# A change to a kernel

A Trainium2 kernel in Tile. Each change is traced through the code before it is run; then its result is given, and at the end why.

## The inputs

From the reference program:

~~~python
D_MODEL = 1024
BATCH = 1
SEQ = 512
DEPTH = 2
GRID_W = 64
CTX_LEN = 256
N_BRANCH = 4
BRANCH_W = 512
Q_BLOCK = 128
ROPE_THETA = 10000.0
NEG_INF = -1e30
LN_EPS = 1e-5
RMS_EPS = 1e-6
MLA_HEADS = 8
MLA_Q_RANK = 256
MLA_KV_RANK = 128
MLA_NOPE = 64
MLA_ROPE = 32
MLA_V = 64
MLA_SCALE = (MLA_NOPE + MLA_ROPE) ** -0.5
RWKV_HEADS = 8
RWKV_HEAD = 64
RWKV_W = RWKV_HEADS * RWKV_HEAD
RWKV_W_LORA = 64
RWKV_A_LORA = 64
RWKV_G_LORA = 128
RWKV_GN_EPS = 64e-5
GQA_HEADS = 8
GQA_KV_HEADS = 2
GQA_HEAD = 64
GQA_SCALE = GQA_HEAD ** -0.5
WIN_HEADS = 8
WIN_KV_HEADS = 2
WIN_HEAD = 64
WINDOW = 128
WIN_SCALE = WIN_HEAD ** -0.5
PEER_HEADS = 8
PEER_N_KEYS = 128
PEER_EXPERTS = PEER_N_KEYS * PEER_N_KEYS
PEER_TOPK = 16
PEER_DQ = 128
PEER_BLOCK = 128
DEEPNORM_ALPHA = (2 * DEPTH) ** 0.25
DEEPNORM_BETA = (8 * DEPTH) ** -0.25
MLA_IN = MLA_Q_RANK + MLA_KV_RANK + MLA_ROPE
RWKV_IN = 3 * RWKV_W + 2 * RWKV_W_LORA + 2 * RWKV_A_LORA + RWKV_G_LORA
GATE_IN = N_BRANCH * D_MODEL
~~~

The reference program's inputs, by name, type and shape:

~~~text
x: float32 [1, 512, 1024]
c: float32 [1, 1024]
ctx: float32 [1, 256, 1024]
c_ctx: float32 [1024]
ada_w: float32 [2, 1024, 6144]
ada_b: float32 [2, 6144]
w_in: float32 [2, 1024, 7968]
mla_q_norm: float32 [2, 256]
mla_kv_norm: float32 [2, 128]
mla_w_uq: float32 [2, 256, 768]
mla_w_ukv: float32 [2, 128, 1024]
rwkv_mu: float32 [2, 2, 1920]
rwkv_w0: float32 [2, 2, 512]
rwkv_w2: float32 [2, 2, 64, 512]
rwkv_a0: float32 [2, 2, 512]
rwkv_a2: float32 [2, 2, 64, 512]
rwkv_g2: float32 [2, 128, 512]
rwkv_k_k: float32 [2, 512]
rwkv_k_a: float32 [2, 512]
rwkv_r_k: float32 [2, 8, 64]
rwkv_ln_g: float32 [2, 512]
rwkv_ln_b: float32 [2, 512]
gqa_q_norm: float32 [2, 64]
gqa_k_norm: float32 [2, 64]
win_sink: float32 [2, 8]
w_branch: float32 [2, 4, 512, 1024]
w_out: float32 [2, 1024, 1024]
ln1_g: float32 [2, 1024]
ln1_b: float32 [2, 1024]
peer_wq: float32 [2, 1024, 1024]
peer_keys: float32 [2, 8, 2, 128, 64]
peer_u: float32 [2, 16384, 1024]
peer_v: float32 [2, 16384, 1024]
ln2_g: float32 [2, 1024]
ln2_b: float32 [2, 1024]
~~~

## The kernel

This version passes the check below. Parts that the changes do not touch are left out, as marked.

~~~python
import math
from contextlib import ExitStack
import concourse.bass as bass
import concourse.tile as tile
from concourse import mybir
from concourse._compat import with_exitstack
F32 = mybir.dt.float32
F32R = mybir.dt.float32r
BF = mybir.dt.bfloat16
U32 = mybir.dt.uint32
AF = mybir.ActivationFunctionType
OP = mybir.AluOpType
AX = mybir.AxisListType
PSUM = bass.MemoryType.PSUM
DRAM = bass.MemoryType.DRAM
P = 128
D = 1024
DC = 8
TL = 512
TC = 256
T = TL + TC
# ... lines 22 to 32 left out
NE = 128
GT = 32
GATHER = (1, 1)
LAG = 24
# ... lines 37 to 41 left out
C_ID, C_ONE, C_IND, C_GMF, C_GMB, C_WMP, C_WMN, C_IOTA, C_SMF = [i * 128 for i in range(9)]
# ... lines 43 to 52 left out
def tile_backbone(ctx: ExitStack, tc: tile.TileContext, I, out, taps=None, upto=99):
    nc = tc.nc
    sy, ac, ve, gp, pe = nc.sync, nc.scalar, nc.vector, nc.gpsimd, nc.tensor
    cnt = [0]
    def nm(s):
        cnt[0] += 1
        return f"{s}_{cnt[0]}"
# ... lines 60 to 64 left out
        if taps is not None and name in taps:
# ... lines 66 to 83 left out
    iota = cst[:, C_IOTA:C_IOTA + P]
# ... lines 85 to 115 left out
    gdr = dram.tile([24, P, NE, GT], F32, name="gdr")
    ascr = dram.tile([NE, P, T], F32, name="ascr")
# ... lines 118 to 124 left out
    def split(pool, src, shape, tag, bufs=None, heng=None, leng=None):
        kw = {} if bufs is None else {"bufs": bufs}
        H = pool.tile(shape, F32R, name=nm(tag + "H"), tag=tag + "H", **kw)
        L = pool.tile(shape, F32R, name=nm(tag + "L"), tag=tag + "L", **kw)
        splitH(heng or ac, H, src)
        (leng or ve).tensor_tensor(L, src, H.bitcast(F32), op=OP.subtract)
        return H, L
    def mm_acc(outs, lhs, rhs, nk):
        for k in range(nk):
            lH, lL = lhs(k)
            rH, rL = rhs(k)
            for a, (lw, rw) in enumerate(((lH, rH), (lH, rL), (lL, rH))):
                for o, lo, hi in outs:
                    pe.matmul(o, lw, rw[:, lo:hi], start=(k == 0 and a == 0), stop=(k == nk - 1 and a == 2))
    def c3(x):
        return x.rearrange("p (c t) -> p c t", t=CH)
    def tr(o, i, n=P):
        pe.transpose(o, i, ident[:n, :n])
    wp = ctx.enter_context(tp(name="wp", bufs=2))
    def view(t, shape):
        if len(shape) == 2:
            return t[:, :shape[1]]
        return t[:, :shape[1] * shape[2]].rearrange("p (a b) -> p a b", b=shape[2])
    def wraw(src, shape, ring=None, bufs=None):
        raw = view((ring or wp).tile([P, 1024], F32, name=nm("wr"), tag="wr", bufs=bufs), shape)
# ... lines 150 to 152 left out
    def wtile(src, shape, pool=None, ring=None):
        pool = pool or wp
        raw = wraw(src, shape, ring)
        H = view(pool.tile([P, 1024], F32R, name=nm("wH"), tag="wH"), shape)
        L = view(pool.tile([P, 1024], F32R, name=nm("wL"), tag="wL"), shape)
        with tc.high_priority():
            ac.copy(H, raw)
            lsplit[0] = ve.tensor_tensor(L, raw, H.bitcast(F32), op=OP.subtract)
        return H, L
    lsplit = [None]
    sc32 = cons.tile([P, DC, 32], F32, name="sc32")
    ve.memset(sc32, 0.0)
    def ada_round(l, r, ps, sb, ring=None):
# ... lines 166 to 176 left out
        pt = ps.tile([P, 512], F32, name="pl")
# ... lines 178 to 191 left out
        ps = es.enter_context(tp(name="adaps", bufs=2, space=PSUM))
# ... lines 193 to 200 left out
        sl, sc = ExitStack(), ExitStack()
        pl = sl.enter_context(tp(name=f"xlat{l}", bufs=1, side="right"))
        pc = sc.enter_context(tp(name=f"xctx{l}", bufs=1, side="right"))
        return sl, sc, [[p.tile([P, DC, n], F32R, name=nm("X")) for _ in range(2)] for p, n in ((pl, TL), (pc, TC))]
    xlat, xctx, X = xtiles(0)
    for l in range(DEPTH):
        last = l == DEPTH - 1
        TN = TL if last else T
        NB = TN // P
        src_x = I["xc"] if l == 0 else xscr
        (XLH, XLL), (XCH, XCL) = X
        with xlat:
            T3B = 12
            with xctx, ExitStack() as e1:
# ... lines 215 to 244 left out
                with ExitStack() as er:
# ... lines 246 to 259 left out
                    def feature(f, m):
                        W = wload(I["w_rwkv"][l, f], [P, DC, P])
                        pw = psw.tile([P, 1024], F32, name="pw")
# ... lines 263 to 277 left out
                        pw = psw.tile([P, 1024], F32, name="pw")
# ... lines 279 to 353 left out
                        pb = psw.tile([P, 1024], F32, name="pw")
# ... lines 355 to 360 left out
                        pv = psw.tile([P, 1024], F32, name="pw")
# ... lines 362 to 373 left out
                    for hp in range(4):
# ... lines 375 to 384 left out
                        late = [lambda v=v, hp=hp: values(hp, v), prepare(hp, r, k, v, kk, rt)]
# ... lines 386 to 424 left out
                def rope(dst, x, b, nh, hd):
# ... lines 426 to 432 left out
                    t4 = t2.rearrange("p h (i two) -> p h i two", two=2)
# ... lines 434 to 437 left out
                def latent(nat):
                    st = s1.tile([P, 6, 2], F32, name="mst")
# ... lines 440 to 464 left out
                def heads(br, nat):
                    ac.dma_start(vscr[br], nat[:, :, 640:768])
                    if br == 0:
                        st = s1.tile([P, 6, 10], F32, name="gst")
# ... lines 469 to 487 left out
                        pw = psw.tile([P, 1024], F32, name="pw")
# ... lines 489 to 497 left out
                def gate_chunk(f, lat, cx, pp, dst):
                    W = wload(I["w_gate"][l, f], [P, DC, P])
                    pw = pp.tile([P, 1024], F32, name="pw")
# ... lines 501 to 529 left out
            with ExitStack() as e2:
                rw = e2.enter_context(tp(name=f"rw{l}", bufs=1))
                psw = e2.enter_context(tp(name=f"s2w{l}", bufs=2, space=PSUM))
                psg = e2.enter_context(tp(name=f"s2g{l}", bufs=1, space=PSUM))
# ... lines 534 to 538 left out
                NDb = rw.tile([P, 32, 32], F32, name="ND")
# ... lines 540 to 548 left out
                class Halves:
# ... lines 550 to 555 left out
                    def load(self, rows, src, first):
                        t = self.t[(0 if first else 1) ^ self.d][rows]
                        if self.d:
                            sy.dma_start(t, src(6, 12) if first else src(0, 6))
                        elif first:
                            sy.dma_start(t[:, 0:4], src(8, 12))
                            sy.dma_start(t[:, 4:6], src(0, 2))
                        else:
                            sy.dma_start(t, src(2, 8))
# ... lines 565 to 576 left out
                def rwkv_pair(hp, loaded):
                    AR, BK, UV = loaded
                    PCs = [pcs[:, hp, d, :] for d in range(2)]
                    X = rw.tile([P, 32, 32], F32, name=nm("X"), tag="X", bufs=1)
# ... lines 581 to 583 left out
                    for d in range(2):
                        for q in (range(3), (2, 1, 0))[d]:
                            pg = psw.tile([P, 1024], F32, name="pw")
# ... lines 587 to 599 left out
                    W = rw.tile([P, 32, 32], F32, name=nm("W"), tag="W", bufs=1)
# ... lines 601 to 636 left out
                    pz = psw.tile([P, 1024], F32, name="pw")
# ... lines 638 to 646 left out
                    po = psw.tile([P, 1024], F32, name="pw")
# ... lines 648 to 659 left out
                    for s in range(NCH):
# ... lines 661 to 663 left out
                        pt = psg.tile([P, 512], F32, name="pg")
# ... lines 665 to 671 left out
                            p0s = psw.tile([P, 2, 512], F32, name="pw", tag="pw")
# ... lines 673 to 678 left out
                        pu = psc.tile([P, 512], F32, name="pc")
# ... lines 680 to 704 left out
                            py = psw.tile([P, 2, 512], F32, name="pw", tag="pw")
# ... lines 706 to 727 left out
                    nb = NB
# ... lines 729 to 742 left out
                    pt = psw.tile([P, 1024], F32, name="pw")
# ... lines 744 to 750 left out
                    pg2 = psw.tile([P, 1024], F32, name="pw")
# ... lines 752 to 756 left out
                def gate_lat(f):
                    H, L = wtile(I["w_gate"][l, f], [P, DC, P])
# ... lines 759 to 781 left out
        LH = [(0, TN // 2), (TN // 2, TN)]
        def dh(n):
            return [(0, 256), (256, n)] if n > 512 else [(0, n)]
        def mean_mm(pm, z, c, lo, hi):
            pe.matmul(pm[:, :hi - lo], ones, z[:, c, lo:hi], start=(c == 0), stop=(c == DC - 1))
        def fold(pool, go, bo, m, kshift, kscale):
            G2 = pool.tile([P, DC, 2], F32, name=nm("G2"), tag="G2")
            B2 = pool.tile([P, DC, 2], F32, name=nm("B2"), tag="B2")
            sc = m[:, kscale * 8:kscale * 8 + 8, :]
# ... lines 791 to 794 left out
        def layer_norm(pool, psv, pm, z, lo, hi, go, bo, dst, GB=None, dests=None, nat=None):
            n = hi - lo
            nb = n // P
# ... lines 798 to 808 left out
            st = pool.tile([P, 8], F32, name=nm("lnst"), tag="lnst", bufs=2)[:, :2 * nb]
# ... lines 810 to 816 left out
            for c in range(DC):
                zc = z[:, c, lo:hi]
                ve.tensor_tensor(zc, zc, pr[:, :n], op=OP.mult)
                if GB is not None:
                    h = lt("hx")
                    for a, b, s in segs(lo, hi):
                        H, L = dests(c, a, b, s)
# ... lines 824 to 828 left out
                    if nat is not None:
                        for b0, t in nat:
                            if lo <= b0 < hi:
                                pt = psv.tile([P, 512], F32, name="pv")
# ... lines 833 to 836 left out
        def gather(rows, tab, ix):
            gp.indirect_dma_start(out=rows, out_offset=None, in_=tab,
                                  in_offset=bass.IndirectOffsetOnAxis(ap=ix, axis=0))
        NY = GATHER[l]
        ND = NB - NY
        TD = ND * P
        NG = TD // GT
        with ExitStack() as ep:
            bigp = ep.enter_context(tp(name=f"big{l}", bufs=1))
            gat = ep.enter_context(tp(name=f"gat{l}", bufs=1))
            def big():
                return bigp.tile([P, DC * TN], F32, name=nm("big"), tag="big")
            gix = [gat.tile([P, P], U32, name=f"gix{y}") for y in range(NY)]
            gcw = [gat.tile([P, P], F32, name=f"gcw{y}") for y in range(NY)]
            hn = [gat.tile([P, D], F32, name=f"hn{y}") for y in range(NY)]
            acc = big().rearrange("p (c t) -> p c t", c=DC)
            with ExitStack() as e3:
# ... lines 854 to 860 left out
                def merge(i, first, Y, ps=None):
                    YH, YL = Y
                    for dp in range(DC // 2):
                        H, L = wtile(I["w_branch"][l, i, dp], [P, 8, P])
# ... lines 865 to 881 left out
                def attend(pool, q, kx, vx, scale, h, o, o0, ranges, masks, sink):
# ... lines 883 to 885 left out
                    S = psw.tile([P, 1024], F32, name="pw")
# ... lines 887 to 904 left out
                    pt = pool.tile([P, T], F32, name=nm("pt"), tag="pt", bufs=3)
# ... lines 906 to 920 left out
                def branch(bi, pool, qget, kget, vget, scale, window, sinks):
                    YH, YL = ytiles()
                    for hp in range(4):
                        for lo, hi, s in streams_l:
                            o = pso.tile([P, 512], F32, name="po")
                            for b in range(lo // P, hi // P):
                                for h in (2 * hp, 2 * hp + 1):
# ... lines 928 to 930 left out
                                    elif window:
# ... lines 932 to 934 left out
                                        if b > 0:
                                            masks.append((512 - nl, wmp))
                                        if b < 3:
                                            masks.append((512 - P, wmn))
                                    else:
                                        rg = [(0, 0, TL), (512, TL, TC)]
                                    attend(pool, qget(h, b), kget(h), vget(h), scale, h, o, b * P - lo, rg, masks,
                                           None if sinks is None else sinks[:, h:h + 1])
                            ac.copy(YH[:, hp, lo:hi], o[:, :hi - lo])
                            ve.tensor_tensor(YL[:, hp, lo:hi], o[:, :hi - lo], YH[:, hp, lo:hi].bitcast(F32),
                                             op=OP.subtract)
                    if taps is not None and f"y{bi}{l}" in taps:
                        tap(f"y{bi}{l}", YH.bitcast(F32))
                    return YH, YL
                yraw = yp.tile([P, 4, TN], F32, name=nm("yraw"), tag="YH")
                YB = ytiles()
                for hp in range(4):
                    ac.dma_start(yraw[:, hp, :], ybscr[:, hp, :TN])
                    ac.copy(YB[0][:, hp, :], yraw[:, hp, :])
                    ve.tensor_tensor(YB[1][:, hp, :], yraw[:, hp, :], YB[0][:, hp, :].bitcast(F32), op=OP.subtract)
                with ExitStack() as em:
                    ml = em.enter_context(tp(name=f"ml{l}", bufs=1))
                    qT = ml.tile([P, 8, TN], F32, name="qT")
                    kT = ml.tile([P, 8, T], F32, name="kT")
                    vm = ml.tile([P, 6, 512], F32, name="vm")
                    with ExitStack() as em2:
# ... lines 961 to 965 left out
                        sy.dma_start(dT, mlascr)
                        sy.dma_start(uq, I["w_uq"][l].rearrange("(c p) n -> p c n", p=P))
                        sy.dma_start(ukv, I["w_ukv"][l])
                        sy.dma_start(kr, krscr)
                        for b in range(6):
                            ts = slice(b * P, (b + 1) * P)
                            for nme in ("q", "k") if b < NB else ("k",):
                                pw = psw.tile([P, 1024], F32, name="pw")
                                x = m2.tile([P, 8, 96], F32, name=nm("xqk"), tag="xqk", bufs=2)
                                if nme == "q":
# ... lines 976 to 980 left out
                                    if b < 4:
                                        ac.copy(x[:, :, :64], p3[:, :, :64])
# ... lines 983 to 987 left out
                                        ve.tensor_tensor(t1, p3[:, :, 64:], cos.unsqueeze(1).to_broadcast([P, 8, 32]),
                                                         op=OP.mult)
                                        x4 = p3[:, :, 64:].rearrange("p h (i two) -> p h i two", two=2)
                                        t4 = t2.rearrange("p h (i two) -> p h i two", two=2)
                                        for j in range(2):
                                            ve.tensor_tensor(t4[:, :, :, j], x4[:, :, :, 1 - j],
                                                             sin[:, :, j].unsqueeze(1).to_broadcast([P, 8, 16]),
                                                             op=OP.mult)
                                        ve.tensor_tensor(x[:, :, 64:], t1, t2, op=OP.add)
                                    else:
                                        ac.copy(x, p3)
                                else:
# ... lines 1000 to 1002 left out
                                    ac.copy(x[:, :, :64], p3[:, :, :64])
                                    gp.tensor_copy(x[:, :, 64:], kr[:, b:b + 1, :].to_broadcast([P, 8, 32]))
                                    ve.tensor_copy(vm[:, b, :].rearrange("p (h d) -> p h d", d=64), p3[:, :, 64:])
                                dst = qT if nme == "q" else kT
                                for h0 in (0, 4):
                                    pt = pst.tile([P, 512], F32, name="ptp")
                                    for j in range(4):
                                        tr(pt[:96, j * P:(j + 1) * P], x[:, h0 + j, :])
                                    ac.copy(dst[:96, h0:h0 + 4, ts], pt[:96].rearrange("p (j t) -> p j t", t=P))
# ... lines 1012 to 1015 left out
                with ExitStack() as em:
                    at = em.enter_context(tp(name=f"at2{l}", bufs=1))
                    prev, pi = YA, 0
                    for br in range(2):
                        gq = em.enter_context(tp(name=f"gq{br}{l}", bufs=1))
                        qg = gq.tile([P, 4, TN], F32, name="qg")
                        kg = gq.tile([P, 2, T], F32, name="kg")
                        vg = gq.tile([P, 6, P], F32, name="vg")
                        sy.dma_start(qg, qscr[br][:, :, :TN])
                        sy.dma_start(kg, kscr[br])
                        sy.dma_start(vg, vscr[br])
# ... lines 1027 to 1038 left out
            ring = ep.enter_context(tp(name=f"ring{l}", bufs=4))
            with ExitStack() as eh:
                hp_ = eh.enter_context(tp(name=f"hp{l}", bufs=1, side="right"))
                HH = hp_.tile([P, DC, TN], F32R, name="HH")
                HL = hp_.tile([P, DC, TN], F32R, name="HL")
                with ExitStack() as e4:
# ... lines 1045 to 1049 left out
                    AH = o4.tile([P, DC, TN], F32R, name="AH")
                    AL = o4.tile([P, DC, TN], F32R, name="AL")
                    z = acc
                    for dc in range(DC):
                        ac.copy(AH[:, dc, :], acc[:, dc, :])
                        ve.tensor_tensor(AL[:, dc, :], acc[:, dc, :], AH[:, dc, :].bitcast(F32), op=OP.subtract)
                    gth = o4.tile([P, DC, 2], F32, name="gth")
                    ve.tensor_scalar(gth, mods[l][:, 16:24, :], 0.5 / ALPHA, None, op0=OP.mult)
                    GB = fold(o4, V_LN1G, V_LN1B, mods[l], 3, 4)
                    for lo, hi in LH:
                        pm = psm.tile([P, 512], F32, name="pm")
                        for dc in range(DC):
                            H, L = wtile(I["w_out"][l, dc], [P, DC, P])
                            xr = o4.tile([P, TN // 2], F32, name=nm("xr"), tag="xr", bufs=3)
                            ac.dma_start(xr, src_x[:, dc, lo:hi])
                            pw = psw.tile([P, 512], F32, name="pw")
                            mm_acc([(pw[:, :hi - lo], lo, hi)],
                                   lambda k: (H[:, k, :], L[:, k, :]), lambda k: (AH[:, k, :], AL[:, k, :]), DC)
                            for a, b, s in segs(lo, hi):
                                ve.scalar_tensor_tensor(z[:, dc, a:b], pw[:, a - lo:b - lo], gth[:, dc, s:s + 1],
                                                        xr[:, a - lo:b - lo], op0=OP.mult, op1=OP.add)
                            mean_mm(pm, z, dc, lo, hi)
                        layer_norm(o4, psv, pm, z, lo, hi, V_LN1G, V_LN1B, xmscr, GB,
                                   lambda c, a, b, s: (HH[:, c, a:b], HL[:, c, a:b]),
                                   [((ND + y) * P, hn[y]) for y in range(NY)])
                tap(f"xm{l}", xmscr[:, :, :TN])
                if upto < 6:
                    return
                with ExitStack() as e5:
                    t5 = e5.enter_context(tp(name=f"t5{l}", bufs=1))
                    u5 = e5.enter_context(tp(name=f"u5{l}", bufs=1))
                    x5 = e5.enter_context(tp(name=f"x5{l}", bufs=1))
                    psu = e5.enter_context(tp(name=f"t5u{l}", bufs=4, space=PSUM))
                    pss = e5.enter_context(tp(name=f"t5s{l}", bufs=2, space=PSUM))
                    psg = e5.enter_context(tp(name=f"t5g{l}", bufs=2, space=PSUM))
                    V16 = t5.tile([P, NB, 8, 2, 16], F32, name="V16")
# ... lines 1086 to 1119 stand in the diff
                        ve.tensor_tensor(cand[:, :, 16:72].rearrange("p h (a b) -> p h a b", b=8),
                                         v1[:, :, 1:8].unsqueeze(3).to_broadcast([P, 8, 7, 8]),
# ... lines 1122 to 1127 stand in the diff
                            x, v, ix = cand[:, h, :], best[:, h, :], pos[:, h, :]
                            x2 = t5.tile([P, P], F32, name=nm("sc2"), tag="sc2", bufs=3)
                            ve.max(v[:, 0:8], x)
                            ve.match_replace(x2[:, :80], v[:, 0:8], x, -3.0e38)
# ... lines 1132 to 1139 stand in the diff
                        ve.tensor_scalar(cu, pos, 7, None, op0=OP.bitwise_and)
                        rf, cf, t9, af, bf = st("rf"), st("cf"), st("t9"), st("af"), st("bf")
                        ve.tensor_copy(rf, ru)
# ... lines 1143 to 1231 stand in the diff
            if upto < 7:
                return
            acc = big().rearrange("p (c t) -> p c t", c=DC)
            stay = TD <= 384
            GV = 4
            an = ep.enter_context(tp(name=f"an{l}", bufs=1))
            gth = an.tile([P, DC, 2], F32, name="gth2")
            ve.tensor_scalar(gth, mods[l][:, 40:48, :], 1.0 / ALPHA, None, op0=OP.mult)
            def residual(c, lo, hi, src, pool, bufs=None):
                xr = pool.tile([P, 512], F32, name=nm("xr"), tag="xr", bufs=bufs)[:, :hi - lo]
                sy.dma_start(xr, xmscr[:, c, lo:hi])
                for a, b, s in segs(lo, hi):
                    ve.scalar_tensor_tensor(acc[:, c, a:b], src[:, a - lo:b - lo], gth[:, c, s:s + 1],
                                            xr[:, a - lo:b - lo], op0=OP.mult, op1=OP.add)
            accn = [an.tile([P, D], F32, name=f"accn{y}") for y in range(NY)]
            def norm_psum():
                return (ep.enter_context(tp(name=f"n7m{l}", bufs=2, space=PSUM)),
                        ep.enter_context(tp(name=f"n7v{l}", bufs=2, space=PSUM)))
            if not stay:
                psm, psn = norm_psum()
            with ExitStack() as e6:
                x6 = e6.enter_context(tp(name=f"x6{l}", bufs=1))
                x6v = e6.enter_context(tp(name=f"x6s{l}", bufs=2 if stay else 6))
                psv = e6.enter_context(tp(name=f"x6v{l}", bufs=1 if stay else 4, space=PSUM))
                vtab = I["peer_v"].rearrange("l i j d -> (l i j) d")
                feed = [(j, y) for j in range(NE) for y in range(-1, NY)]
                ready = []
                def fetch():
                    if not feed:
                        return
                    j, y = feed.pop(0)
                    raw = ring.tile([P, D], F32, name=nm("vr"), tag="wr")
                    if y < 0:
                        sy.dma_start(raw, I["peer_v"][l][:, j, :])
                    else:
                        gather(raw, vtab, gix[y][:, j:j + 1])
                    ready.append(raw)
                def vload(j):
                    pool = wp if j % (2 if stay else 4) == 0 else x6v
                    raw = ready.pop(0)
                    H = pool.tile([P, D], F32R, name=nm("wH"), tag="wH")
                    L = pool.tile([P, D], F32R, name=nm("wL"), tag="wL")
                    ac.copy(H, raw)
                    return raw, H, L
                def vrest(raw, H, L):
                    ve.tensor_tensor(L, raw, H.bitcast(F32), op=OP.subtract)
                    fetch()
                    return H, L
                def chosen(j):
                    for y in range(NY):
                        rows = ready.pop(0)
                        if j == 0:
                            ve.tensor_scalar(accn[y], rows, gcw[y][:, 0:1], None, op0=OP.mult)
                        else:
                            ve.scalar_tensor_tensor(accn[y], rows, gcw[y][:, j:j + 1], accn[y],
                                                    op0=OP.mult, op1=OP.add)
                        fetch()
                NGR = NE // GV
                GA, AT = {}, {}
                def loadg(g):
                    if g < NGR:
                        GA[g] = x6.tile([P, NG, GV, GT], F32, name=nm("Gt"), tag="Gt", bufs=2)
                        sy.dma_start(GA[g], gdr[0:NG, :, GV * g:GV * g + GV, :].rearrange("b p j t -> p b j t"))
                def loada(h):
                    if h < NE // 2:
                        AT[h] = x6.tile([P, 2, TD], F32, name=nm("at"), tag="at", bufs=3)
                        sy.dma_start(AT[h], ascr[2 * h:2 * h + 2, :, :TD].rearrange("j p t -> p j t"))
                CC, VV = {}, {}
                def aux(j):
                    g, jj = j // GV, j % GV
                    def a0():
                        if jj == 0:
                            CC[g] = [x6.tile([P, GV, TD], F32R, name=nm(n), tag=n, bufs=2) for n in ("CH", "CL")]
                        VV[j] = vload(j)
                        at = AT[j // 2][:, j % 2]
                        ve.tensor_tensor(at.rearrange("p (b t) -> p b t", t=GT),
                                         at.rearrange("p (b t) -> p b t", t=GT), GA[g][:, :, jj, :], op=OP.mult)
                        if jj == GV - 1:
                            loadg(g + 2)
                    def a1():
                        ac.copy(CC[g][0][:, jj], AT[j // 2][:, j % 2])
                        VV[j] = vrest(*VV[j])
                    def a2():
                        ve.tensor_tensor(CC[g][1][:, jj], AT[j // 2][:, j % 2], CC[g][0][:, jj].bitcast(F32), op=OP.subtract)
# ... lines 1316 to 1318 left out
                for _ in range(4):
# ... lines 1320 to 1326 left out
                with tc.manual_schedule(engines={mybir.EngineType.PE, mybir.EngineType.DVE,
                                                 mybir.EngineType.Activation}):
# ... lines 1329 to 1331 left out
                    if stay:
                        for j in range(NE):
                            nxt = aux(j + 1) if j < NE - 1 else []
                            H, L = VV.pop(j)
                            CH_, CL_ = CC[j // GV]
                            for dc in range(DC):
                                ds = slice(dc * P, (dc + 1) * P)
                                for i, (w, x) in enumerate(((H, CH_), (H, CL_), (L, CH_))):
                                    pe.matmul(pacc[dc][:, :TD], w[:, ds], x[:, j % GV, :], start=(j == 0 and i == 0),
                                              stop=(j == NE - 1 and i == 2))
                                if dc % 2 and nxt:
                                    nxt.pop(0)()
                    else:
                        for g in range(NGR):
                            nxt = [f for j in range(GV * (g + 1), min(NE, GV * (g + 2))) for f in aux(j)]
                            Vs = [VV.pop(GV * g + k) for k in range(GV)]
                            CH_, CL_ = CC[g]
                            for lo, hi in dh(TD):
                                for dc in range(DC):
                                    pv = psv.tile([P, 512], F32, name="pv")
                                    mm_acc([(pv[:, :hi - lo], lo, hi)],
                                           lambda k: (Vs[k][0][:, dc * P:(dc + 1) * P], Vs[k][1][:, dc * P:(dc + 1) * P]),
                                           lambda k: (CH_[:, k, :], CL_[:, k, :]), GV)
                                    if nxt:
                                        nxt.pop(0)()
# ... lines 1357 to 1361 left out
                if stay:
                    n7 = e6.enter_context(tp(name=f"xr{l}", bufs=4))
                    for c in range(DC):
                        residual(c, 0, TD, pacc[c], n7)
# ... lines 1366 to 1372 left out
            if not last:
                xlat, xctx, X = xtiles(l + 1)
                GB = fold(n7, V_LN2G, V_LN2B, mods[l + 1], 0, 1)
                def dests(c, a, b, s):
                    o = TL * s
                    return X[s][0][:, c, a - o:b - o], X[s][1][:, c, a - o:b - o]
            for lo, hi in ((0, TD), (TD, TN)) if stay else ((0, 256), (256, TN)):
                if hi == TN:
                    for y in range(NY):
                        b0 = (ND + y) * P
                        for c0 in (0, 4):
                            pt = psn.tile([P, 512], F32, name="pv")
                            for c in range(4):
                                tr(pt[:, c * P:(c + 1) * P], accn[y][:, (c0 + c) * P:(c0 + c + 1) * P])
# ... lines 1387 to 1394 left out
def host_layout(inputs):
    import numpy as np
    A = {k: np.asarray(v) for k, v in inputs.items()}
# ... lines 1398 to 1400 left out
    def lhs(w):
        L, K, M = w.shape
# ... lines 1403 to 1493 left out
~~~

## The check

Each version is built for the chip and then run in the instruction-level simulator with its race detector on. The run must end, and the outputs must be finite and agree with the reference within bounds. A version can fail by a data race, a semaphore race, a deadlock, NaN or inf, wrong values, a read of memory that it has not written, or a refusal by the build. The simulator fills memory that was never written with NaN and refuses most reads of bytes that still belong to an earlier tile. Tile gives a tile its slot at its first write; tiles of one tag take their slots in the order in which the code first writes them, while other ready work may be reordered; a deadlock over slots is found when the kernel is built.

## Change 1, to the kernel above

~~~diff
--- before.py
+++ after.py
@@ -1086,34 +1086,21 @@
                     I16 = t5.tile([P, NB, 8, 2, 16], U32, name="I16")
                     keys = t5.tile([P, 8, P], F32, name="keys")
                     sy.dma_start(keys, I["keysT"][l])
-                    for lo, hi in LH:
-                        nb = (hi - lo) // P
-                        for h in range(8):
-                            H, L = wtile(I["peer_wq"][l, h], [P, DC, P])
-                            q = t5.tile([P, TN // 2], F32, name=nm("pq"), tag="pq", bufs=2)
-                            pw = psu.tile([P, 512], F32, name="pu")
-                            mm_acc([(pw[:, :hi - lo], lo, hi)],
-                                   lambda k: (H[:, k, :], L[:, k, :]), lambda k: (HH[:, k, :], HL[:, k, :]), DC)
-                            ac.copy(q, pw[:, :hi - lo])
-                            sc = t5.tile([P, 2, TN // 2], F32, name=nm("sc"), tag="sc", bufs=2)
+                    clock = {"pe": 0.0, "ve": 0.0}
+                    work = []
+                    def topk(lo, h, sc):
+                        for j in range((LH[0][1]) // P):
                             for s in range(2):
-                                pz = pss.tile([P, 512], F32, name="ps")
-                                for j in range(nb):
-                                    pe.matmul(pz[:, j * P:(j + 1) * P],
-                                              q[s * 64:s * 64 + 64, j * P:(j + 1) * P],
-                                              keys[s * 64:s * 64 + 64, h, :], start=True, stop=True)
-                                ac.copy(sc[:, s, :], pz[:, :nb * P])
-                            for j in range(nb):
-                                for s in range(2):
-                                    x = sc[:, s, j * P:(j + 1) * P]
-                                    v, ix = V16[:, lo // P + j, h, s, :], I16[:, lo // P + j, h, s, :]
-                                    x2 = t5.tile([P, P], F32, name=nm("sc2"), tag="sc2", bufs=3)
-                                    ve.max(v[:, 0:8], x)
-                                    ve.match_replace(x2, v[:, 0:8], x, -3.0e38)
-                                    ve.max(v[:, 8:16], x2)
-                                    ve.max_index(ix[:, 0:8], v[:, 0:8], x)
-                                    ve.max_index(ix[:, 8:16], v[:, 8:16], x2)
-                    def select(b):
+                                x = sc[:, s, j * P:(j + 1) * P]
+                                v, ix = V16[:, lo // P + j, h, s, :], I16[:, lo // P + j, h, s, :]
+                                x2 = t5.tile([P, P], F32, name=nm("sc2"), tag="sc2", bufs=3)
+                                ve.max(v[:, 0:8], x)
+                                ve.match_replace(x2, v[:, 0:8], x, -3.0e38)
+                                ve.max(v[:, 8:16], x2)
+                                ve.max_index(ix[:, 0:8], v[:, 0:8], x)
+                                ve.max_index(ix[:, 8:16], v[:, 8:16], x2)
+                                yield 1.05
+                    def select(b, out):
                         v1, v2 = V16[:, b, :, 0, :], V16[:, b, :, 1, :]
                         cand = t5.tile([P, 8, 80], F32, name=nm("cand"), tag="cand", bufs=2)
                         ve.tensor_tensor(cand[:, :, 0:16], v2, v1[:, :, 0:1].to_broadcast([P, 8, 16]), op=OP.add)
@@ -1122,6 +1109,7 @@
                                          v2[:, :, 0:8].unsqueeze(2).to_broadcast([P, 8, 7, 8]), op=OP.add)
                         ve.tensor_tensor(cand[:, :, 72:80], v1[:, :, 8:16], v2[:, :, 0:1].to_broadcast([P, 8, 8]),
                                          op=OP.add)
+                        yield 0.9
                         best = t5.tile([P, 8, 16], F32, name=nm("best"), tag="best", bufs=2)
                         pos = t5.tile([P, 8, 16], U32, name=nm("pos"), tag="pos", bufs=2)
                         for h in range(8):
@@ -1132,8 +1120,12 @@
                             ve.max(v[:, 8:16], x2[:, :80])
                             ve.max_index(ix[:, 0:8], v[:, 0:8], x)
                             ve.max_index(ix[:, 8:16], v[:, 8:16], x2[:, :80])
+                            yield 0.8
                         def st(name):
                             return t5.tile([P, 8, 16], F32, name=nm(name), tag="st", bufs=8)
+                        w = st("w")
+                        ve.tensor_tensor(w, best, best[:, :, 0:1].to_broadcast([P, 8, 16]), op=OP.subtract)
+                        ac.activation(w, w, AF.Exp)
                         ru = t5.tile([P, 8, 16], U32, name=nm("ru"), tag="ru", bufs=2)
                         cu = t5.tile([P, 8, 16], U32, name=nm("cu"), tag="cu", bufs=2)
                         ve.tensor_scalar(ru, pos, 3, None, op0=OP.logical_shift_right)
@@ -1143,89 +1135,191 @@
                         ve.tensor_copy(cf, cu)
                         ve.scalar_tensor_tensor(t9, rf, 9.0, cf, op0=OP.is_equal, op1=OP.mult)
                         ve.tensor_scalar(af, rf, -1.0, 0.0, op0=OP.add, op1=OP.max)
+                        yield 1.6
                         ve.tensor_tensor(af, af, t9, op=OP.add)
                         ve.tensor_tensor(bf, cf, t9, op=OP.subtract)
                         ve.tensor_scalar(rf, rf, 1.0, 8.0, op0=OP.is_equal, op1=OP.mult)
                         ve.tensor_tensor(bf, bf, rf, op=OP.add)
                         i16 = t5.tile([P, 8, 2, 16], F32, name=nm("i16"), tag="i16", bufs=2)
                         ve.tensor_copy(i16, I16[:, b])
+                        zs = t5.tile([P, 8], F32, name=nm("zs"), tag="zs", bufs=2)
+                        ve.tensor_reduce(zs, w, axis=AX.X, op=OP.add)
+                        ve.reciprocal(zs, zs)
+                        ve.tensor_tensor(w, w, zs.unsqueeze(2).to_broadcast([P, 8, 16]), op=OP.mult)
+                        yield 1.6
                         sel = []
                         for s, pf in ((0, af), (1, bf)):
                             oh = t5.tile([P, 8, 16, 16], F32, name=nm("oh"), tag="oh", bufs=1)
                             ve.tensor_tensor(oh, pf.unsqueeze(3).to_broadcast([P, 8, 16, 16]),
                                              iota[:, :16].unsqueeze(1).unsqueeze(1).to_broadcast([P, 8, 16, 16]),
                                              op=OP.is_equal)
+                            yield 2.2
                             ve.tensor_tensor(oh, oh, i16[:, :, s, :].unsqueeze(2).to_broadcast([P, 8, 16, 16]),
                                              op=OP.mult)
+                            yield 2.2
                             o_ = st("sel")
                             ve.tensor_reduce(o_, oh, axis=AX.X, op=OP.add)
                             sel.append(o_)
-                        w = st("w")
-                        ve.tensor_tensor(w, best, best[:, :, 0:1].to_broadcast([P, 8, 16]), op=OP.subtract)
-                        ac.activation(w, w, AF.Exp)
-                        zs = t5.tile([P, 8], F32, name=nm("zs"), tag="zs", bufs=2)
-                        ve.tensor_reduce(zs, w, axis=AX.X, op=OP.add)
-                        ve.reciprocal(zs, zs)
-                        ve.tensor_tensor(w, w, zs.unsqueeze(2).to_broadcast([P, 8, 16]), op=OP.mult)
-                        return [x.rearrange("p h k -> p (h k)") for x in (sel[0], sel[1], w)]
-                    for y in range(NY):
-                        si, sj, w = select(ND + y)
-                        ve.scalar_tensor_tensor(si, si, 128.0, sj, op0=OP.mult, op1=OP.add)
-                        if l:
-                            ve.tensor_scalar(si, si, float(l * NE * NE), None, op0=OP.add)
-                        ve.tensor_copy(gix[y], si)
-                        ve.tensor_copy(gcw[y], w)
-                    for b in range(ND):
-                        sel = select(b)
-                        pt = pss.tile([P, 512], F32, name="ps")
-                        for j, x in enumerate(sel):
-                            tr(pt[:, j * P:(j + 1) * P], x)
-                        T3 = t5.tile([P, 3, P], F32, name=nm("T3"), tag="T3", bufs=2)
-                        ac.copy(T3, pt[:, :384].rearrange("p (j t) -> p j t", t=P))
-                        for hb in range(P // GT):
-                            Gs = big()[:, :NE * GT].rearrange("p (n t) -> p n t", t=GT)
-                            for t4 in range(0, GT, 4):
-                                t_ = hb * GT + t4
-                                pg = psg.tile([P, 4, P], F32, name="pg")
-                                A = t5.tile([P, 4, P], F32, name=nm("A"), tag="A", bufs=2)
-                                ve.tensor_tensor(A, iota.unsqueeze(1).to_broadcast([P, 4, P]),
-                                                 T3[:, 0, t_:t_ + 4].unsqueeze(2).to_broadcast([P, 4, P]),
-                                                 op=OP.is_equal)
-                                for j in range(4):
-                                    B = t5.tile([P, P], F32, name=nm("B"), tag="B", bufs=6)
-                                    ve.tensor_scalar(B, iota, T3[:, 1, t_ + j:t_ + j + 1], T3[:, 2, t_ + j:t_ + j + 1],
-                                                     op0=OP.is_equal, op1=OP.mult)
-                                    pe.matmul(pg[:, j, :], A[:, j, :], B, start=True, stop=True)
-                                ac.copy(Gs[:, :, t4:t4 + 4], pg.rearrange("p t j -> p j t"))
-                            ac.dma_start(gdr[b * (P // GT) + hb], Gs)
+                            yield 2.2
+                        out.extend(x.rearrange("p h k -> p (h k)") for x in (sel[0], sel[1], w))
+                    def route():
+                        for y in range(NY):
+                            o = []
+                            yield from select(ND + y, o)
+                            si, sj, w = o
+                            ve.scalar_tensor_tensor(si, si, 128.0, sj, op0=OP.mult, op1=OP.add)
+                            if l:
+                                ve.tensor_scalar(si, si, float(l * NE * NE), None, op0=OP.add)
+                            ve.tensor_copy(gix[y], si)
+                            ve.tensor_copy(gcw[y], w)
+                            todo.extend((k, y) for k in range(P))
+                            yield 0.8
+                        last_ = None
+                        for b in range(ND):
+                            o = []
+                            yield from select(b, o)
+                            pt = pss.tile([P, 512], F32, name="ps")
+                            for j, x in enumerate(o):
+                                tr(pt[:, j * P:(j + 1) * P], x)
+                            T3 = t5.tile([P, 3, P], F32, name=nm("T3"), tag="T3", bufs=2)
+                            ac.copy(T3, pt[:, :384].rearrange("p (j t) -> p j t", t=P))
+                            N0 = t5.tile([P, P], F32, name=nm("N0"), tag="N0", bufs=2)
+                            ac.mul(N0, T3[:, 0, :], -1.0)
+                            yield 0.0
+                            for hb in range(P // GT):
+                                for t4 in range(0, GT, 4):
+                                    t_ = hb * GT + t4
+                                    A = t5.tile([P, 4, P], F32, name=nm("A"), tag="A", bufs=2)
+                                    for j in range(4):
+                                        ac.activation(A[:, j, :], iota, AF.Square, bias=N0[:, t_ + j:t_ + j + 1])
+                                    ac.activation(A, A, AF.Relu, bias=1.0, scale=-1.0)
+                                    Bs = [t5.tile([P, P], F32, name=nm("B"), tag="B", bufs=8) for _ in range(4)]
+                                    for j in range(4):
+                                        ve.tensor_scalar(Bs[j], iota, T3[:, 1, t_ + j:t_ + j + 1],
+                                                         T3[:, 2, t_ + j:t_ + j + 1], op0=OP.is_equal, op1=OP.mult)
+                                    if last_ is not None:
+                                        place(*last_)
+                                    last_ = (b * (P // GT) + hb, t4, A, Bs)
+                                    yield 1.05
+                        place(*last_)
+                    Gs_ = [None]
+                    def place(i, t4, A, Bs):
+                        if t4 == 0:
+                            Gs_[0] = big()[:, :NE * GT].rearrange("p (n t) -> p n t", t=GT)
+                        Gs = Gs_[0]
+                        pg = psg.tile([P, 4, P], F32, name="pg")
+                        for j in range(4):
+                            pe.matmul(pg[:, j, :], A[:, j, :], Bs[j], start=True, stop=True)
+                        clock["pe"] += 0.46
+                        ac.copy(Gs[:, :, t4:t4 + 4], pg.rearrange("p t j -> p j t"))
+                        if t4 == GT - 4:
+                            ac.dma_start(gdr[i], Gs)
+                    def background():
+                        while work and clock["ve"] <= clock["pe"]:
+                            c = next(work[0], None)
+                            if c is None:
+                                work.pop(0)
+                            else:
+                                clock["ve"] += c
                     acts = [u5.tile([P, P], F32, name=f"acts{y}") for y in range(NY)]
                     utab = I["peer_u"].rearrange("l e d -> (l e) d")
-                    todo = [(k, y) for k in range(P) for y in range(NY)]
+                    todo = []
                     held = []
-                    def dots(n):
-                        for rows, k, y in held[:n]:
-                            with tc.high_priority(), tc.issue_after(lsplit[0].ins):
-                                ve.scalar_tensor_tensor(rows, rows, 1.0, hn[y], op0=OP.mult, op1=OP.mult,
-                                                        accum_out=acts[y][:, k:k + 1])
-                        del held[:n]
-                    for j in range(NE):
-                        H, L = wtile(I["uT"][l, j], [P, DC, P], x5 if j % 3 == 2 else wp, ring=ring)
-                        a = u5.tile([P, TD], F32, name=nm("ga"), tag="ga", bufs=3)
-                        for lo, hi in dh(TD):
-                            pu = psu.tile([P, 512], F32, name="pu")
-                            mm_acc([(pu[:, :hi - lo], lo, hi)],
-                                   lambda k: (H[:, k, :], L[:, k, :]), lambda k: (HH[:, k, :], HL[:, k, :]), DC)
-                            ac.activation(a[:, lo:hi], pu[:, :hi - lo], AF.Gelu)
-                        ac.dma_start(ascr[j][:, :TD], a)
-                        dots(len(held))
-                        n = len(todo) * 1.0 / max(1, NE - 1 - j)
-                        while j >= LAG and todo and len(held) < n:
+                    order = []
+                    nu = 0
+                    for i in range(16):
+                        if i >= 6:
+                            order.append(("u", nu))
+                            nu += 1
+                        order.append(("q", i))
+                    order += [("u", j) for j in range(nu, NE)]
+                    raws, HLs, span = {}, {}, [0]
+                    def load(n):
+                        if n < len(order):
+                            kind, i = order[n]
+                            raws[n] = view(ring.tile([P, 1024], F32, name=nm("wr"), tag="wr"), [P, DC, P])
+                            sy.dma_start(raws[n], I["peer_wq"][l, i % 8] if kind == "q" else I["uT"][l, i])
+                    def cut(n):
+                        if n < len(order):
+                            raw = raws.pop(n)
+                            pool = x5 if n % 3 == 2 else wp
+                            HLs[n] = [view(pool.tile([P, 1024], F32R, name=nm(t), tag=t), [P, DC, P]) for t in ("wH", "wL")]
+                            ac.copy(HLs[n][0], raw)
+                            ve.tensor_tensor(HLs[n][1], raw, HLs[n][0].bitcast(F32), op=OP.subtract)
+                            clock["ve"] += 1.15
+                    def rows_in(n):
+                        span[0] = span[0] or len(todo) and (len(order) - 2 - n) / len(todo)
+                        while todo and n >= len(order) - 2 - len(todo) * span[0]:
                             k, y = todo.pop(0)
                             rows = ring.tile([P, D], F32, name=nm("rows"), tag="wr")
-                            with tc.high_priority():
-                                gather(rows, utab, gix[y][:, k:k + 1])
+                            gather(rows, utab, gix[y][:, k:k + 1])
                             held.append((rows, k, y))
-                    dots(len(held))
+                    def dot():
+                        rows, k, y = held.pop(0)
+                        ve.scalar_tensor_tensor(rows, rows, 1.0, hn[y], op0=OP.mult, op1=OP.mult,
+                                                accum_out=acts[y][:, k:k + 1])
+                        clock["ve"] += 1.2
+                    def product(n, pw, lo, hi):
+                        H, L = HLs[n]
+                        for k in range(DC):
+                            for i, (w, x) in enumerate(((H, HH), (H, HL), (L, HH))):
+                                pe.matmul(pw[:, :hi - lo], w[:, k, :], x[:, k, lo:hi], start=(k == 0 and i == 0),
+                                          stop=(k == DC - 1 and i == 2))
+                            clock["pe"] += 3 * (hi - lo) / 2400.0
+                            if k % 2:
+                                background()
+                    def scores(i, q):
+                        lo, hi = LH[i // 8]
+                        nb = (hi - lo) // P
+                        while len(work) > 1:
+                            clock["ve"] += sum(work.pop(0))
+                        sc = t5.tile([P, 2, TN // 2], F32, name=nm("sc"), tag="sc", bufs=2)
+                        for s in range(2):
+                            pz = pss.tile([P, 512], F32, name="ps")
+                            for j in range(nb):
+                                pe.matmul(pz[:, j * P:(j + 1) * P], q[s * 64:s * 64 + 64, j * P:(j + 1) * P],
+                                          keys[s * 64:s * 64 + 64, i % 8, :], start=True, stop=True)
+                            ac.copy(sc[:, s, :], pz[:, :nb * P])
+                        clock["pe"] += 0.23 * nb
+                        work.append(topk(lo, i % 8, sc))
+                        if i == 15:
+                            work.append(route())
+                    with tc.manual_schedule(engines={mybir.EngineType.PE, mybir.EngineType.DVE,
+                                                     mybir.EngineType.Activation}):
+                        for n in range(3):
+                            load(n)
+                        for n in range(2):
+                            cut(n)
+                        late = None
+                        for n, (kind, i) in enumerate(order):
+                            load(n + 3)
+                            cut(n + 2)
+                            rows_in(n)
+                            if kind == "q":
+                                lo, hi = LH[i // 8]
+                                pw = psu.tile([P, 512], F32, name="pu")
+                                product(n, pw, lo, hi)
+                                q = t5.tile([P, TN // 2], F32, name=nm("pq"), tag="pq", bufs=2)
+                                ac.copy(q, pw[:, :hi - lo])
+                                if late:
+                                    scores(*late)
+                                late = (i, q)
+                            else:
+                                a = u5.tile([P, TD], F32, name=nm("ga"), tag="ga", bufs=3)
+                                for lo, hi in dh(TD):
+                                    pu = psu.tile([P, 512], F32, name="pu")
+                                    product(n, pu, lo, hi)
+                                    if late:
+                                        scores(*late)
+                                        late = None
+                                    ac.activation(a[:, lo:hi], pu[:, :hi - lo], AF.Gelu)
+                                ac.dma_start(ascr[i][:, :TD], a)
+                            del HLs[n]
+                            while len(held) > 1 or held and n == len(order) - 1:
+                                dot()
+                        for x in work:
+                            for _ in x:
+                                pass
                     for y in range(NY):
                         ac.activation(acts[y], acts[y], AF.Gelu)
                         ve.tensor_tensor(gcw[y], gcw[y], acts[y], op=OP.mult)
~~~

### Trace

1. Hunks, in order.
   - The q/score loop is removed. `topk` becomes a generator (tag `sc2`, V16, I16). `clock` is a Python dict and `work` a Python list.
   - `select(b, out)` gains yields. `w` and its Exp move to the front of tag `st` (8 slots); the `zs` lines move up.
   - `route` adds tile `N0` (2 slots), builds A on ScalarE with Square and Relu, raises B from 6 to 8 slots, and delays `place` by one step.
   - `place` and `background` write `pg` (2 banks), Gs (tag `big`, 1 slot) and gdr.
   - `load`, `cut`, `rows_in`, `dot`, `product` and `scores` use ring tag `wr` (4), `wH`/`wL` in wp (2) and x5 (1), `pu` (4 banks), `ps` (2 banks), `pq` (2) and `sc` (2).
   - The main loop runs in a manual schedule of PE, DVE and Activation. `tc.high_priority`, `issue_after` and `LAG` leave this stage.

2. Order list. For i = 0..5 only q entries are added; for i = 6..15 a u entry comes before each q, giving u0..u9, so `nu` = 10. Then u10..u127 follow. Length is 16 + 128 = 144; q15 is n = 25 and n = 143 is u127. Every q and every u appears once. That count closes.

3. Manual order makes one question decisive: does any tile's first write need a slot whose last accessor comes later in the code?
   - `wH`/`wL`: iteration 1 runs `cut(3)` in wp, where indices 0 and 1 sit. Product 0 is already emitted, so index 0's slot can free. `cut(2)` took x5; `cut(5)` comes in iteration 3, after product(2). In a middle trip, n = 60, `cut(62)` takes x5, last held by 59, whose product is emitted. Pattern n % 3 keeps two of any three consecutive in wp. No cycle.
   - `pq`: q(i) is copied while `late` holds q(i-1); `scores(*late)` follows, so two are live and the next finds one free.

4. `sc` has two slots. `scores(i)` first runs `while len(work) > 1: clock["ve"] += sum(work.pop(0))`, leaving at most topk(i-1). So sc(i-2) has had all its readers emitted before the `ac.copy` into sc(i). At i = 15 `work` becomes at most [topk14, topk15, route]. `background` takes `work[0]` only, so `route` starts after both topk generators end and V16/I16 are complete. For layer 0, `LH[0][1] // P` = 3 and lo is 0 or 384, giving blocks 0..5; for layer 1 it is 2, giving blocks 0..3. All are written before `select`.

5. Tag `st`: w, rf, cf, t9, af, bf and two sel make exactly 8. Does the next select's `w` meet a live tile? For y the readers are the `si` arithmetic and the copies to gix and gcw; for b they are the three `tr` calls. Both are emitted before the next `select`. The Exp on `w` precedes the `zs` reduction in code. The slots are enough.

6. A has 2 slots, B 8. A step writes A and four B, then `place(*last_)` consumes the previous A and four B. Two A and eight B are live at the peak, and the next step finds one A and four B freed. The final `place(*last_)` handles the last. `last_` passes tiles already computed, so T3 (2) and N0 (2) need not outlive their block.

7. Gs: `place` calls `big()` at t4 = 0 only. At t4 = 28 `ac.dma_start(gdr[i], Gs)` is emitted. The next `big()` is first written by `ac.copy`, waiting on that DMA, which is earlier on the queue. i = b*4 + hb reaches 19 in layer 0 and 11 in layer 1, within 24. The earlier `acc` is read last in the layer norm.

8. `place` and the transposes may fall inside an open accumulation group, since `product` calls `background()` after each odd k. Does their start=True clear the open group? The Trainium skill's PSUM page says a first matmul clears written-bits over its own 2 KiB bank only. `pg`, `ps` and `pu` are separate banks (4 + 2 + 2 = 8). The partial sum survives.

9. Is every acts column written? `todo` fills only when `route` finishes its first select, so a late fill would leave acts unwritten.
   - Layer 0: each u adds 24*640/2400 = 6.4 to the PE clock, a cut 1.15 to the DVE clock. The y select costs about 18, after at most two topk of 6.3. It ends within a few u past n = 26, say n = 30.
   - Then `span` = 112/128 = 0.875. At n = 30, 142 - 128*0.875 = 30 admits one row; 127 gives 30.9, stop. Later trips take one or two.
   - At n = 142 any `todo` length passes, since 142 - len*span ≤ 142. At n = 143 `held` is emptied.
   - Layer 1: 3.84 per u, still well before 142.
   All 128 columns are covered. Remaining `route` work is drained by `for x in work`.

10. Ring `wr`, 4 slots. At iteration n: L(n+2) until its cut, L(n+3), one held row; then after the cut one or two new rows, at most L(n+3) + 1 + 2 = 4. A third row would wait only for the dot of an older row, which does not depend on it. At the next trip L(n+3), one held row and L(n+4) make three. `dot` runs after `gather`, whose index gix was written before `todo` was filled.

11. The A arithmetic: Square(iota - T3[0]) then Relu(1 - x), giving 1 at equality and 0 elsewhere for integers. The ScalarE page gives func(scale*in + bias), so `bias=N0[:, t_ + j:t_ + j + 1]` is a legal per-partition operand and `scale=-1.0` an immediate. N0 is written by `ac.mul` from T3 before its reads. `bias=1.0` is a constant, which that page allows; the builder's treatment of a constant bias is not printed. Values match the removed `is_equal`.

12. Matmul operands: `product` repeats the three-term order of `mm_acc`, start at k = 0, i = 0 and stop at k = 7, i = 2. Widths 256, 384 fit one bank. `scores` places at most 384 columns in `ps`, the same slices as before.

13. Names: `todo`, `place` and `order` are closed over and bound before any generator runs. `late` is reset to None. `out` is shadowed only inside `select`. No name is read early.

14. Space: growth is N0 1024 bytes plus two B of 512, 2 KiB in all. The constants' allocations are left out, so no total can be formed.

15. Weighing. No slot cycle, unordered access or unwritten read follows from the printed lines. The riskiest new access is `acts`, written only if `todo` fills in time; `n >= len(order) - 2 - len(todo) * span[0]` with the last-trip drain closes it. Residual risk is space (2 KiB against an unseen total) and the constant bias. The forecast is that it will pass.

Verdict before the run: it passes the check (chance of passing: 80 in 100).

### Result

The version passed the check.

## Why change 1 passed

A near version deadlocked:

~~~text
DeadlockException: Deadlock detected!
Tile wr_4403_38759 (needed by I-38760, InstDMACopy from kernel.py::151) is waiting for a slot of tag 'wr' of pool 'wp' (bufs=2); all of that tag's slots are held by wr_4390_38623, wr_4395_38690.
Tile sc_1914_15908 (needed by I-15913, InstTensorCopy from kernel.py::1276) is waiting for a slot of tag 'sc' of pool 't50' (bufs=2); all of that tag's slots are held by sc_1898_15784, sc_1906_15846.
Tile wr_1944_16184 (needed by I-16185, InstDMACopy from kernel.py::1238) is waiting for a slot of tag 'wr' of pool 'ring0' (bufs=4); all of that tag's slots are held by wr_1907_15857, wr_1915_15919, wr_1927_16032, wr_1933_16077.
[cut]
~~~

From that version to this one (the hunks that bear on the fault; 4 others are left out):

~~~diff
--- before.py
+++ after.py
@@ -1268,4 +1272,6 @@
                         lo, hi = LH[i // 8]
                         nb = (hi - lo) // P
+                        while len(work) > 1:
+                            clock["ve"] += sum(work.pop(0))
                         sc = t5.tile([P, 2, TN // 2], F32, name=nm("sc"), tag="sc", bufs=2)
                         for s in range(2):
~~~

The easiest break is tag `sc`, two slots, in a manual schedule of PE, DVE and Activation. Per score entry in layer 0 the clocks add 24*384/2400 + 0.23*3 = 4.53 on PE, but 1.15 for `cut` plus 6*1.05 for `topk` = 7.45 on DVE. `background()` stops when `clock["ve"]` exceeds `clock["pe"]`, so `topk` falls behind.

In the passing version `while len(work) > 1:` with `clock["ve"] += sum(work.pop(0))` exhausts older generators before the new `sc`. At most `topk(i-1)` stays pending, so every reader of the tile two back precedes `ac.copy(sc[:, s, :], pz[:, :nb * P])` in the code.

The near version lacks those two lines. Its message shows `sc_1914_15908`, needed by `I-15913`, an `InstTensorCopy`, waiting for a slot, with `sc_1898_15784` and `sc_1906_15846` holding both slots. Likely cycle: the blocked copy holds up Activation; the next `cut` puts its H copy behind it; that cut's DVE subtraction waits for H; the missing `topk` reads come behind the subtraction. The full `ring0` fits uncut loads behind this. The message does not name the pair.

The rule comes from the code and the message. The move of `big()` into `place`, printed in change 1, changes no slot order, since a slot is taken at first write; `todo` is empty this early, so `rows_in` is idle.

On a chip. No chip run of this version is shown, and a pass in the simulator leaves that open.

The trace in hindsight. The forecast was right. Step 4 decided it: it quotes the drain in `scores` and concludes that the readers of sc(i-2) are emitted first, which is the line the near version lacks.

One number is false. Step 9, "The y select costs about 18": the yields sum to 0.9 + 8*0.8 + 2*1.6 + 6*2.2 = 23.7. Its "say n = 30" is a guess; the fill may come a few entries later, still far before n = 142, so the conclusion stands.

Step 15 names `acts` as the riskiest access, while the neighbouring run failed at `sc`. Step 14 rested on left-out lines; the pass settles its space doubt and the constant-bias doubt of step 11.

To carry over. When generators interleave readers of a small-slot tile into a manual schedule, check that all readers of the tile whose slot is reused are emitted before the new tile's first write, even when the pacing clock lets them lag.
